# Tidying of names and constants: the scheduler's mixer argument, the semaphore for the Pool engine's initial fills, and where the output-tile split is defined

A Trainium2 kernel in raw Bass, reviewed for correctness before it was run.

## The reference

~~~python
import jax, jax.numpy as jnp
from jax import lax
import numpy as np
D_MODEL = 1024
BATCH = 1
SEQ = 1024
DEPTH = 1
HEAD_DIM = 64
NSA_HEADS = 8
NSA_KV = 2
SWA_HEADS = 8
SWA_KV = 2
SWA_WINDOW = 128
NSA_CMP_LEN = 32
NSA_CMP_STRIDE = 16
NSA_CMP_HIDDEN = 4 * HEAD_DIM
NSA_SEL_LEN = 64
NSA_TOP_N = 16
NSA_WINDOW = 512
BLOCK_Q = 128
SEL_Q_BLOCK = 64
D_FF = 4 * D_MODEL
LN_EPS = 1e-5
NEG_INF = -1e30
FORCE_SCORE = 1e9
NSA_Q = NSA_HEADS * HEAD_DIM
NSA_KVW = NSA_KV * HEAD_DIM
SWA_Q = SWA_HEADS * HEAD_DIM
SWA_KVW = SWA_KV * HEAD_DIM
IN_SIZES = (NSA_Q, NSA_KVW, NSA_KVW, NSA_KVW, NSA_KVW, NSA_KVW, NSA_KVW, 3 * NSA_HEADS, SWA_Q, SWA_KVW, SWA_KVW, D_MODEL, D_MODEL)
IN_COLS = sum(IN_SIZES)
kernel_name = "nsa_swa_sink_hybrid_deepnorm"
def split_offsets():
    offs, acc = [], 0
    for s in IN_SIZES[:-1]:
        acc += s
        offs.append(acc)
    return offs
def layer_norm(x, g, b):
    xf = x.astype(jnp.float32)
    mu = jnp.mean(xf, -1, keepdims=True)
    var = jnp.mean(jnp.square(xf - mu), -1, keepdims=True)
    y = (xf - mu) * lax.rsqrt(var + LN_EPS)
    return (y * g.astype(jnp.float32) + b.astype(jnp.float32)).astype(x.dtype)
def alibi_slopes(n):
    return jnp.exp2(-8.0 * jnp.arange(1, n + 1, dtype=jnp.float32) / n)
def banded_attention(q, k, v, slopes, window, sinks=None):
    B, S, H, dh = q.shape
    G = k.shape[2]
    R = H // G
    nb = S // BLOCK_Q
    nprev = window // BLOCK_Q
    pad = nprev * BLOCK_Q
    def band(z):
        zp = jnp.pad(z, ((0, 0), (pad, 0), (0, 0), (0, 0))).reshape(B, nb + nprev, BLOCK_Q, G, dh)
        return jnp.concatenate([zp[:, i:i + nb] for i in range(nprev + 1)], axis=2)
    kb, vb = band(k), band(v)
    qb = q.reshape(B, nb, BLOCK_Q, G, R, dh)
    scores = jnp.einsum('bnqgrd,bnkgd->bgrnqk', qb, kb).astype(jnp.float32) * (dh ** -0.5)
    blk = jnp.arange(nb)[:, None] * BLOCK_Q
    t = blk + jnp.arange(BLOCK_Q)[None, :]
    s = blk - pad + jnp.arange((nprev + 1) * BLOCK_Q)[None, :]
    dist = t[:, :, None] - s[:, None, :]
    valid = (dist >= 0) & (dist < window) & (s[:, None, :] >= 0)
    scores = scores - slopes.reshape(G, R, 1, 1, 1) * dist
    scores = jnp.where(valid, scores, NEG_INF)
    if sinks is not None:
        sink = jnp.broadcast_to(sinks.astype(jnp.float32).reshape(1, G, R, 1, 1, 1), scores.shape[:-1] + (1,))
        probs = jax.nn.softmax(jnp.concatenate([scores, sink], -1), -1)[..., :-1]
    else:
        probs = jax.nn.softmax(scores, -1)
    out = jnp.einsum('bgrnqk,bnkgd->bnqgrd', probs.astype(v.dtype), vb)
    return out.reshape(B, S, G, R, dh)
def compress_blocks(blocks, pos, w1, w2):
    h = jax.nn.gelu(jnp.einsum('bclgd,ldf->bcgf', blocks + pos[:, None, :], w1))
    return jnp.einsum('bcgf,fd->bcgd', h, w2)
def selection_overlap(n_c, n_sel):
    ci = jnp.arange(n_c)[:, None] * NSA_CMP_STRIDE
    sj = jnp.arange(n_sel)[None, :] * NSA_SEL_LEN
    ov = jnp.minimum(ci + NSA_CMP_LEN, sj + NSA_SEL_LEN) - jnp.maximum(ci, sj)
    return jnp.clip(ov, 0, None).astype(jnp.float32) / NSA_CMP_LEN
def selected_attention(q, k, v, sel, slopes):
    B, S, G, R, dh = q.shape
    k_top = sel.shape[-1]
    nq = S // SEL_Q_BLOCK
    n_keys = k_top * NSA_SEL_LEN
    k_t = k.transpose(0, 2, 1, 3)
    v_t = v.transpose(0, 2, 1, 3)
    bi = jnp.arange(B)[:, None, None]
    gi = jnp.arange(G)[None, :, None]
    offs = jnp.arange(NSA_SEL_LEN)
    scale = dh ** -0.5
    def one_block(args):
        qb, ib, tb = args
        pos = (ib[..., None] * NSA_SEL_LEN + offs).reshape(B, G, -1)
        kg = k_t[bi, gi, pos].reshape(B, G, SEL_Q_BLOCK, n_keys, dh)
        vg = v_t[bi, gi, pos].reshape(B, G, SEL_Q_BLOCK, n_keys, dh)
        sc = jnp.einsum('bqgrd,bgqnd->bgrqn', qb, kg).astype(jnp.float32) * scale
        dist = tb[:, None] - pos.reshape(B, G, 1, SEL_Q_BLOCK, n_keys)
        sc = sc - slopes.reshape(1, G, R, 1, 1) * dist
        p = jax.nn.softmax(jnp.where(dist >= 0, sc, NEG_INF), -1)
        return jnp.einsum('bgrqn,bgqnd->bqgrd', p.astype(vg.dtype), vg)
    qs = q.reshape(B, nq, SEL_Q_BLOCK, G, R, dh).transpose(1, 0, 2, 3, 4, 5)
    ids = sel.reshape(B, G, nq, SEL_Q_BLOCK, k_top).transpose(2, 0, 1, 3, 4)
    ts = jnp.arange(S).reshape(nq, SEL_Q_BLOCK)
    out = lax.map(one_block, (qs, ids, ts))
    return out.transpose(1, 0, 2, 3, 4, 5).reshape(B, S, G, R, dh)
def nsa_attention(q, kc, vc, ks, vs, kw, vw, gates, slopes, pos_k, w1k, w2k, pos_v, w1v, w2v):
    B, S, G, R, dh = q.shape
    scale = dh ** -0.5
    n_c = (S - NSA_CMP_LEN) // NSA_CMP_STRIDE + 1
    n_sel = S // NSA_SEL_LEN
    k_top = min(NSA_TOP_N, n_sel)
    t = jnp.arange(S)
    idx = jnp.arange(n_c)[:, None] * NSA_CMP_STRIDE + jnp.arange(NSA_CMP_LEN)[None, :]
    k_cmp = compress_blocks(kc[:, idx], pos_k, w1k, w2k)
    v_cmp = compress_blocks(vc[:, idx], pos_v, w1v, w2v)
    sc = jnp.einsum('bsgrd,bcgd->bgrsc', q, k_cmp).astype(jnp.float32) * scale
    blk_end = jnp.arange(n_c) * NSA_CMP_STRIDE + NSA_CMP_LEN - 1
    c_valid = blk_end[None, :] <= t[:, None]
    has_block = (t >= NSA_CMP_LEN - 1).astype(jnp.float32)[:, None]
    p_cmp = jax.nn.softmax(jnp.where(c_valid, sc, NEG_INF), -1) * has_block
    o_cmp = jnp.einsum('bgrsc,bcgd->bsgrd', p_cmp.astype(v_cmp.dtype), v_cmp)
    imp = jnp.einsum('bgrsc,cj->bgsj', p_cmp, selection_overlap(n_c, n_sel))
    j = jnp.arange(n_sel)[None, :]
    cur = (t // NSA_SEL_LEN)[:, None]
    forced = (j == 0) | (j == cur) | (j == cur - 1)
    causal = j * NSA_SEL_LEN <= t[:, None]
    imp = jnp.where(forced, FORCE_SCORE, jnp.where(causal, imp, -FORCE_SCORE))
    _, sel = lax.top_k(imp, k_top)
    o_slc = selected_attention(q, ks, vs, sel, slopes)
    o_win = banded_attention(q.reshape(B, S, G * R, dh), kw, vw, slopes, NSA_WINDOW)
    g = jax.nn.sigmoid(gates.astype(jnp.float32)).astype(q.dtype).reshape(B, S, G, R, 3)
    return g[..., 0:1] * o_cmp + g[..., 1:2] * o_slc + g[..., 2:3] * o_win
def hybrid_mixer(u, w_in, pos_k, w1k, w2k, pos_v, w1v, w2v, sinks, w_branch_a, w_branch_b, w_out):
    B, S, _ = u.shape
    q_a, kc, vc, ks, vs, kw, vw, g_a, q_b, k_b, v_b, gate_a, gate_b = jnp.split(u @ w_in, split_offsets(), axis=-1)
    def heads(z, n):
        return z.reshape(B, S, n, HEAD_DIM)
    slopes = alibi_slopes(SWA_HEADS + NSA_HEADS)
    o_a = nsa_attention(q_a.reshape(B, S, NSA_KV, NSA_HEADS // NSA_KV, HEAD_DIM),
                        heads(kc, NSA_KV), heads(vc, NSA_KV), heads(ks, NSA_KV), heads(vs, NSA_KV),
                        heads(kw, NSA_KV), heads(vw, NSA_KV), g_a, slopes[SWA_HEADS:],
                        pos_k, w1k, w2k, pos_v, w1v, w2v)
    o_b = banded_attention(heads(q_b, SWA_HEADS), heads(k_b, SWA_KV), heads(v_b, SWA_KV),
                           slopes[:SWA_HEADS], SWA_WINDOW, sinks)
    y_a = o_a.reshape(B, S, NSA_Q) @ w_branch_a
    y_b = o_b.reshape(B, S, SWA_Q) @ w_branch_b
    merged = jax.nn.sigmoid(gate_a) * y_a + jax.nn.sigmoid(gate_b) * y_b
    return merged @ w_out
def setup_inputs(seed: int = 0) -> dict:
    key = jax.random.key(seed)
    ks = jax.random.split(key, 18)
    beta = (8.0 * DEPTH) ** -0.25
    def nrm(k, shape, scale):
        return jax.random.normal(k, shape, jnp.float32) * scale
    return {
        "x": nrm(ks[0], (BATCH, SEQ, D_MODEL), 1.0),
        "w_in": nrm(ks[1], (DEPTH, D_MODEL, IN_COLS), D_MODEL ** -0.5),
        "cmp_pos_k": nrm(ks[2], (DEPTH, NSA_CMP_LEN, HEAD_DIM), 0.02),
        "cmp_w1_k": nrm(ks[3], (DEPTH, NSA_CMP_LEN, HEAD_DIM, NSA_CMP_HIDDEN), (NSA_CMP_LEN * HEAD_DIM) ** -0.5),
        "cmp_w2_k": nrm(ks[4], (DEPTH, NSA_CMP_HIDDEN, HEAD_DIM), NSA_CMP_HIDDEN ** -0.5),
        "cmp_pos_v": nrm(ks[5], (DEPTH, NSA_CMP_LEN, HEAD_DIM), 0.02),
        "cmp_w1_v": nrm(ks[6], (DEPTH, NSA_CMP_LEN, HEAD_DIM, NSA_CMP_HIDDEN), (NSA_CMP_LEN * HEAD_DIM) ** -0.5),
        "cmp_w2_v": nrm(ks[7], (DEPTH, NSA_CMP_HIDDEN, HEAD_DIM), NSA_CMP_HIDDEN ** -0.5),
        "sink_logits": nrm(ks[8], (DEPTH, SWA_HEADS), 0.5),
        "w_branch_a": nrm(ks[9], (DEPTH, NSA_Q, D_MODEL), beta * NSA_Q ** -0.5),
        "w_branch_b": nrm(ks[10], (DEPTH, SWA_Q, D_MODEL), beta * SWA_Q ** -0.5),
        "w_out": nrm(ks[11], (DEPTH, D_MODEL, D_MODEL), beta * D_MODEL ** -0.5),
        "ln1_g": 1.0 + nrm(ks[12], (DEPTH, D_MODEL), 0.02),
        "ln1_b": nrm(ks[13], (DEPTH, D_MODEL), 0.02),
        "w_up": nrm(ks[14], (DEPTH, D_MODEL, D_FF), D_MODEL ** -0.5),
        "w_down": nrm(ks[15], (DEPTH, D_FF, D_MODEL), beta * D_FF ** -0.5),
        "ln2_g": 1.0 + nrm(ks[16], (DEPTH, D_MODEL), 0.02),
        "ln2_b": nrm(ks[17], (DEPTH, D_MODEL), 0.02),
    }
def reference(x, w_in, cmp_pos_k, cmp_w1_k, cmp_w2_k, cmp_pos_v, cmp_w1_v, cmp_w2_v, sink_logits,
              w_branch_a, w_branch_b, w_out, ln1_g, ln1_b, w_up, w_down, ln2_g, ln2_b):
    alpha = (2.0 * DEPTH) ** 0.25
    h = x
    for l in range(DEPTH):
        mix = hybrid_mixer(h, w_in[l], cmp_pos_k[l], cmp_w1_k[l], cmp_w2_k[l], cmp_pos_v[l], cmp_w1_v[l],
                           cmp_w2_v[l], sink_logits[l], w_branch_a[l], w_branch_b[l], w_out[l])
        h = layer_norm(alpha * h + mix, ln1_g[l], ln1_b[l])
        ff = jnp.square(jax.nn.relu(h @ w_up[l])) @ w_down[l]
        h = layer_norm(alpha * h + ff, ln2_g[l], ln2_b[l])
    return h
_drawn_inputs = setup_inputs
def setup_inputs(seed=0):
    import zlib
    import numpy as np
    out = dict(_drawn_inputs(seed))
    spreads = {}
    factors = {'cmp_pos_k': 8.0,
     'cmp_w1_k': 8.0,
     'cmp_w2_k': 7.933,
     'cmp_pos_v': 8.0,
     'cmp_w1_v': 3.642,
     'sink_logits': 8.0,
     'ln1_g': 2.774,
     'ln2_g': 8.172,
     'ln2_b': 8.219,
     'ln1_b': 6.667}
    for name, (base, spread) in spreads.items():
        noise = np.random.default_rng([zlib.crc32(name.encode()), seed]).standard_normal(out[name].shape)
        drawn = base * np.exp(spread * noise) if base else spread * noise
        out[name] = __import__('jax').numpy.asarray(drawn.astype(out[name].dtype))
    for name, factor in factors.items():
        out[name] = (out[name] * factor).astype(out[name].dtype)
    return out
~~~

## The kernel before

This version passed the check below.

Parts that the change does not touch are left out, as marked.

~~~python
from contextlib import ExitStack
import numpy as np
import concourse.bass as bass
from concourse import mybir
F32 = mybir.dt.float32
F32R = mybir.dt.float32r
ALU = mybir.AluOpType
ACT = mybir.ActivationFunctionType
P = 128
SEQ = 1024
D_MODEL = 1024
HEAD_DIM = 64
HEADS = 8
KV = 2
R = HEADS // KV
CMP_LEN = 32
CMP_STRIDE = 16
CMP_HIDDEN = 4 * HEAD_DIM
SWA_WINDOW = 128
NSA_WINDOW = 512
D_FF = 4 * D_MODEL
LN_EPS = 1e-5
MASKED = 2.0 ** 100
ALPHA = 2.0 ** 0.25
QB = SEQ // P
KT = D_MODEL // P
HALF = 512
CB = 64
CT = CMP_LEN * HEAD_DIM // P
BRANCHES = 3
CHUNK = 2
CHUNKS = D_FF // (CHUNK * P)
KVW = KV * HEAD_DIM
COL_QA = 0
COL_KC = HEADS * HEAD_DIM
COL_VC = COL_KC + KVW
COL_KS = COL_VC + KVW
COL_VS = COL_KS + KVW
COL_KW = COL_VS + KVW
COL_VW = COL_KW + KVW
COL_GA = COL_VW + KVW
COL_QB = COL_GA + BRANCHES * HEADS
COL_KB = COL_QB + HEADS * HEAD_DIM
COL_VB = COL_KB + KVW
COL_GATE_A = COL_VB + KVW
COL_GATE_B = COL_GATE_A + D_MODEL
SLOPES = [2.0 ** (-8.0 * (i + 1) / (2 * HEADS)) for i in range(2 * HEADS)]
GATES = 2 * D_MODEL // P
TURNS = {"swa": 1, "nsa": 3}
PT_RING = 4
EAGER = {"sums": 0.14, "stage_high": -0.22}
HANDOVER = 0.15
GELU_IN = (2.0 / np.pi) ** 0.5
def mixer(u):
    return "swa" if u["kind"] == "swa" else "nsa"
def at_least(engine, sem, count):
    if not (isinstance(count, int) and count <= 0):
        engine.wait_ge(sem, count)
def attention_units():
    units, step, part, seg, block = [], 0, 0, 0, 0
    for kind, g, qb in ([("swa", g, qb) for g in range(KV) for qb in range(QB)]
                        + [(kind, g, qb) for g in range(KV) for qb in range(QB) for kind in ("slc", "wc")]):
        u = {"kind": kind, "g": g, "qb": qb, "step": step, "number": len(units), "parts": [], "blocks": []}
        if kind == "swa":
            first = max(0, qb - SWA_WINDOW // P)
            keys = (qb + 1 - first) * P
            u["parts"] = [[{"r": r, "what": "swa", "key0": first * P, "keys": keys, "score0": 0,
                            "table0": 2 * P - keys, "at": 0}] for r in range(R)]
            u["blocks"] = [("swa", kb, (kb - first) * P) for kb in range(first, qb + 1)]
# ... lines 70 to 74 left out
        else:
            first = max(0, qb - NSA_WINDOW // P)
            keys = (qb + 1 - first) * P
            width = NSA_WINDOW + P
            u["parts"] = [[{"r": r, "what": "cmp", "key0": 0, "keys": CB, "score0": keys,
                            "table0": 0, "at": width},
                           {"r": r, "what": "win", "key0": first * P, "keys": keys, "score0": 0,
                            "table0": width - keys, "at": 0}] for r in range(R)]
            u["blocks"] = [("win", kb, (kb - first) * P) for kb in range(first, qb + 1)] + [("cmp", 0, width)]
        u["part0"], u["seg0"], u["block0"] = part, seg, block
        part += len(u["parts"])
        for segs in u["parts"]:
            for s in segs:
                s["number"], s["column"] = seg, seg - u["seg0"]
                seg += 1
        block += len(u["blocks"])
        u["segs"] = [s for segs in u["parts"] for s in segs]
        u["first_of_step"] = kind != "wc"
        u["last_of_step"] = kind != "slc"
        step += u["last_of_step"]
        units.append(u)
    return units, step, seg, block
def attention_orders(units, mixer, q_free, score_free, block_free):
    def cost(kind, u, i):
        if kind in ("scores", "maxima", "exp", "scale"):
            keys = [s["keys"] for s in u["parts"][i]]
            return {"scores": sum(2 * max(0.11, n / 2400) for n in keys), "maxima": sum(0.07 + n / 960 for n in keys),
                    "exp": sum(0.31 + n / 1200 for n in keys), "scale": sum(0.25 + n / 1200 for n in keys)}[kind]
        return {"stage_high": 0.85, "stage_low": 0.85, "sinks": 0.1, "sums": 0.08, "turn": 0.43, "high": 0.5,
                "low": 0.62, "weigh": 0.43, "out_low": 0.5, "out": 0.7, "split_high": 1.0, "split_low": 1.15,
                "branch_high": 1.0, "branch_low": 1.15,
                "gate_piece": 1.3, "gate_out": 1.1}[kind]
    engines = {"pe": ("weigh", "turn", "scores", "gate_piece"),
               "act": ("split_high", "gate_out", "out_low", "high", "exp", "stage_high"),
               "dve": ("split_low", "out", "low", "sums", "stage_low", "maxima"),
               "pool": ("scale", "sinks")}
    if mixer == "nsa":
        engines = {"pe": ("turn", "weigh", "scores"),
                   "act": ("out_low", "high", "exp", "stage_high", "branch_high"),
                   "dve": ("out", "low", "sums", "maxima", "stage_low", "branch_low"), "pool": ("scale",)}
    steps = [u for u in units if u["first_of_step"]]
    parts = [(u, i) for u in units for i in range(len(u["parts"]))]
    blocks = [(u, i) for u in units for i in range(len(u["blocks"]))]
    swa = [u for u in units if u["kind"] == "swa"]
    ends_of_step = [u for u in units if u["last_of_step"]]
    work = {"stage_high": [(u, 0) for u in steps], "stage_low": [(u, 0) for u in steps],
            "out_low": [(u, 0) for u in ends_of_step], "out": [(u, 0) for u in ends_of_step], "sinks": [(u, 0) for u in swa],
            **{k: parts for k in ("scores", "maxima", "exp", "sums", "scale")},
            **{k: blocks for k in ("turn", "high", "low", "weigh")}, "gate_piece": [(None, n) for n in range(GATES * KT)],
            "gate_out": [(None, b) for b in range(GATES)],
            "split_high": [(None, b) for b in range(GATES + 2)], "split_low": [(None, b) for b in range(GATES + 2)]}
    turns = TURNS[mixer]
    if mixer == "swa":
        ends = {kind: [0.0] * (2 if kind.startswith("split") else 0) for kind in work}
        work = {kind: [x for x in items if x[0] is None or x[0]["kind"] == "swa"] for kind, items in work.items()}
    else:
        ends = {kind: [0.0] * sum(x[0] is None or x[0]["kind"] == "swa" for x in items) for kind, items in work.items()}
        work.update(branch_high=[(None, 0)], branch_low=[(None, 0)])
        ends.update(branch_high=[], branch_low=[])
    def needs(kind, u, i, n):
        if u is None:
            u = {"number": 0, "part0": 0, "parts": [], "block0": 0, "blocks": [], "step": 0, "kind": None}
        return {"stage_high": {"scores": q_free[min(n, len(q_free) - 1)]}, "stage_low": {"stage_high": n + 1},
                "scores": {"stage_low": u["step"] + 1, "maxima": score_free[min(n, len(score_free) - 1)]},
                "maxima": {"scores": n + 1, "turn": block_free[u["number"]]},
                "sinks": {"turn": block_free[u["number"]]},
                "exp": {"maxima": n + 1, "sinks": u["step"] + 1 if u["kind"] == "swa" else 0},
                "sums": {"exp": n + 1}, "scale": {"sums": n + 1},
                "turn": {"scale": u["part0"] + len(u["parts"]), "low": n + 1 - turns}, "high": {"turn": n + 1, "weigh": n + 1 - PT_RING},
                "low": {"high": n + 1}, "weigh": {"low": n + 1, "out": u["step"]},
                "branch_high": {}, "branch_low": {"branch_high": 1},
                "split_high": {"gate_piece": KT * (n - 1)}, "split_low": {"split_high": n + 1},
                "gate_piece": {"split_low": n // KT + 1, "gate_out": n // KT - 1}, "gate_out": {"gate_piece": KT * (n + 1)},
                "out_low": {"weigh": u["block0"] + len(u["blocks"]), "out": n}, "out": {"out_low": n + 1}}[kind]
# ... lines 149 to 167 left out
def layer(nc, x, w_in, pos_k, w1_k, w2_k, pos_v, w1_v, w2_v, sinks, w_branch_a, w_branch_b, w_out,
# ... lines 169 to 174 left out
    def sem(name):
        return ctx.enter_context(nc.semaphore(name))
    ident = sb("ident", 0, [P, P])
    sink_row = sb("sink_row", 0.5625, [P, HEADS])
    sink_neg = sb("sink_neg", 0.59375, [P, HEADS])
# ... lines 180 to 182 left out
    rstd = sb("rstd", 0.9375, [P, 2, 2])
    seen = sb("seen", 1.0, [P, 1])
    posT = sb("posT", 1.125, [P, 2 * CT])
    pos_nat = sb("pos_nat", 1.25, [2 * CT, P])
# ... lines 187 to 199 left out
    t_win = sb("t_win", 205, [P, NSA_WINDOW + P])
    t_cmp = sb("t_cmp", 66, [P, QB, CB])
    p_slc = sb("p_slc", 68, [P, R, SEQ])
    p_wc = sb("p_wc", 84, [P, R, NSA_WINDOW + 2 * P])
    pt_hi, pt_lo, q_st, o_sum, m_neg, row_l, row_s = {}, {}, {}, {}, {}, {}, {}
    for m, pt_at, q_at, small_at in (("swa", 2, 122, 137.5), ("nsa", 96, 112, 118)):
        pt_hi[m] = [sb(f"pt_hi_{m}{i}", pt_at + 4 * i, [P, R, P], F32R) for i in range(PT_RING)]
        pt_lo[m] = [sb(f"pt_lo_{m}{i}", pt_at + 2 + 4 * i, [P, R, P], F32R) for i in range(PT_RING)]
# ... lines 208 to 218 left out
    kcs = [sb(f"kcs{i}", 122 + 4 * i, [P, SEQ]) for i in range(2 * KV)]
    cx = [sb(f"cx{i}", 138 + 8 * i, [P, CT, KV, CB]) for i in range(2)]
    cw1 = [sb(f"cw1{i}", 154 + 16 * i, [P, CT, CMP_HIDDEN]) for i in range(2)]
    cw2k = sb("cw2k", 186, [P, 2, 2, HEAD_DIM])
# ... lines 223 to 247 left out
    g_u = sb("g_u", 198, [P, 2 * 2 * P])
    g_out = sb("g_out", 200, [P, 2, 2, KV, CB])
    vT = sb("vT", 194, [P, SEQ])
    gaT = sb("gaT", 198, [P, SEQ])
    wd_lo = [sb(f"wd_lo{i}", 194 + 4 * i, [P, D_MODEL], F32R) for i in range(2)]
    k_hi["cmp"] = sb("k_hi_cmp", 202, [P, KV, CB], F32R)
    k_lo["cmp"] = sb("k_lo_cmp", 202.5, [P, KV, CB], F32R)
    v_hl["cmp"] = sb("v_hl_cmp", 203, [P, 1, KV, 2 * HEAD_DIM], F32R)
    gate = sb("gate", 204, [P, QB, BRANCHES * HEADS])
    wo_raw = sb("wo_raw", 202, [P, D_MODEL])
    gates_dram = nc.dram_tensor("gates", [2, KT, P, SEQ], F32, kind="Internal").ap()
    sums2 = sb("sums2", 202, [P, QB, 2])
    mv2 = sb("mv2", 202.125, [P, QB, 2])
    rstd2 = sb("rstd2", 202.25, [P, QB, 3])
    squares = sb("squares", 203, [P, D_MODEL])
    ps = ctx.enter_context(nc.psum_tensor("ps", [P, 8, HALF], F32))
    def wide(bank):
        return ps[:, bank:bank + 2, :].rearrange("p a b -> p (a b)")
    def score_row(part):
        first, banks = score_bank[part]
        return ps[:, first:first + banks, :].rearrange("p a b -> p (a b)")
    def tiles(bank):
        return ps[:, bank:bank + 2, :].rearrange("p a (b c) -> p (a b) c", c=P)
    SCORE_BANKS = {"swa": (4, 5), "nsa": (0, 1, 2, 3)}
    TURN_BANKS = {"swa": (6,), "nsa": (4, 5, 6)}
    OUT_BANK = 7
    HIDDEN_BANK, SMALL_BANK = 6, 7
    POS_BANK = 3
    H_BANK = (4, 6, 2, 4, 6, 4, 6, 4)
    Y_BANK = ((0, 2), (4, 6))
    const_ready = sem("const_ready")
    window_masks_ready = sem("window_masks_ready")
    masks_ready = sem("masks_ready")
    pool_step = sem("pool_step")
    small_in = sem("small_in")
    sinks_in = sem("sinks_in")
    cmp_w_in = sem("cmp_w_in")
    x_in = [sem(f"x_in{i}") for i in range(4)]
    x_turned = [sem(f"x_turned{i}") for i in range(2)]
    xh_ready = [sem(f"xh_ready{i}") for i in range(2)]
    xl_ready = [sem(f"xl_ready{i}") for i in range(2)]
    w_loaded = [sem(f"w_loaded{i}") for i in range(2)]
    w_hi_ready = [sem(f"w_hi_ready{i}") for i in range(2)]
    w_lo_ready = [sem(f"w_lo_ready{i}") for i in range(2)]
    product_done = [sem(f"product_done{i}") for i in range(2)]
    product_taken = [sem(f"product_taken{i}") for i in range(2)]
    pos_turned = sem("pos_turned")
    pos_ready = sem("pos_ready")
    kc_ready = sem("kc_ready")
    vc_ready = sem("vc_ready")
    cx_ready = sem("cx_ready")
    hidden_done = sem("hidden_done")
    hidden_copied = sem("hidden_copied")
    tanh_done = sem("tanh_done")
    gelu_step = sem("gelu_step")
# ... lines 303 to 382 left out
    stored = sem("stored")
    units, STEPS, SEGS, BLOCKS = attention_units()
    last_unit_of = {}
    for u in units:
        u["buffer"] = {"swa": f"swa{u['step'] % 2}", "slc": "slc", "wc": "wc"}[u["kind"]]
        before = last_unit_of.get(u["buffer"])
        u["buffer_free"] = before["block0"] + len(before["blocks"]) if before else 0
        last_unit_of[u["buffer"]] = u
    parts_of = [sum(len(u["parts"]) for u in units if u["step"] <= step) for step in range(STEPS)]
    q_free = [0, 0] + parts_of[:STEPS - 2]
    score_bank, scores_free = [], []
    for m, banks in SCORE_BANKS.items():
        holds, at_bank = [(0, 0)] * len(banks), 0
        for u in units:
            for p in u["parts"] if mixer(u) == m else []:
                wanted = -(-max(s["score0"] + s["keys"] for s in p) // HALF)
                at_bank = at_bank % len(banks) + at_bank % wanted
# ... lines 400 to 403 left out
                at_bank += wanted
    orders = {m: attention_orders(units, m, q_free, [parts for parts, _ in scores_free],
                                  [u["buffer_free"] for u in units]) for m in SCORE_BANKS}
    SWA_STEPS = sum(u["kind"] == "swa" for u in units)
    SWA_BLOCKS = sum(len(u["blocks"]) for u in units if u["kind"] == "swa")
    SWA_SEGS = sum(len(u["segs"]) for u in units if u["kind"] == "swa")
# ... lines 410 to 413 left out
    def turn_bank(u, t):
        return TURN_BANKS[mixer(u)][t % TURNS[mixer(u)]]
    def query_scale(u, r):
        return float(np.float32(-HEAD_DIM ** -0.5 / slope(u, {"r": r})))
    def table(u, s):
        if s["what"] == "cmp":
            return t_cmp[:, u["qb"], :]
        t = {"slc": t_slc, "win": t_win, "swa": t_swa}[s["what"]]
        return t[:, s["table0"]:s["table0"] + s["keys"]]
    def heads_out(u):
        return qb_ if u["kind"] == "swa" else qa
    W_COLS = ([COL_QB, COL_QB + P, COL_KB, COL_VB, COL_QB + 2 * P, COL_QB + 3 * P]
              + [col + j * P for j in range(KT) for col in (COL_GATE_A, COL_GATE_B)]
              + [COL_KC, COL_VC] + [COL_QA + j * P for j in range(4)] + [COL_KS, COL_VS, COL_KW, COL_VW, COL_GA])
    GATE_USE = 3
    NSA_USE = GATE_USE + KT
    UP_USE = ((len(W_COLS) + 1) // 2, len(W_COLS) // 2)
    def wait_taken(engine, slot, uses):
        if GATE_USE < uses <= NSA_USE:
            engine.wait_ge(gate_copied[slot], uses - GATE_USE)
        elif uses > 0:
            engine.wait_ge(product_taken[slot], uses if uses <= GATE_USE else uses - KT)
    SHIFTED_BY_POOL = QB - 1
    def columns(w, col):
        return w[0, :, bass.ds(col, P)].rearrange("(k p) c -> p k c", p=P)
    block = ctx.enter_context(nc.Block())
    @block.sync
    def _(sp):
        def load_x(n, slot, tile, loaded, used):
            at_least(sp, used[slot], n)
            sp.dma_start(x_raw[slot][:, :], x[0, bass.ds(tile * P, P), :]).then_inc(loaded[slot], 16)
        def load_w(slot, n, src):
            at_least(sp, w_lo_ready[slot], n)
            sp.dma_start(w_raw[slot][:, :, :], src).then_inc(w_loaded[slot], 16)
        def load_row(slot, n, src):
            at_least(sp, row_lo_ready[slot], n)
            sp.dma_start(row_raw[slot][:, :], src).then_inc(row_loaded[slot], 16)
        def load_block(b):
            load_w(b % 2, b // 2, columns(w_in, W_COLS[b]))
        for t in range(QB):
            if t >= 4:
                sp.wait_ge(x_turned[t % 2], (t - 4) // 2 + 1)
            sp.dma_start(x_first[t % 4][:, :], x[0, t * P:(t + 1) * P, :]).then_inc(x_in[t % 4], 16)
            if t == 3:
# ... lines 458 to 524 left out
        for slot in range(CHUNK):
            load_w(slot, UP_USE[slot] + 1, columns(w_up, (CHUNK + slot) * P))
        sp.wait_ge(ln_done, QB)
        sp.dma_start(ln_g[:, :], ln2_g[0].partition_broadcast(P)).then_inc(ln_in, 16)
        sp.dma_start(ln_b[:, :], ln2_b[0].partition_broadcast(P)).then_inc(ln_in, 16)
        with sp.Fori(0, CHUNKS - 2) as c:
            for slot in range(CHUNK):
                load_w(slot, c + (UP_USE[slot] + 2), columns(w_up, (c * CHUNK + (2 * CHUNK + slot)) * P))
            for slot in range(CHUNK):
                load_row(slot, c + 1, w_down[0, bass.ds((c * CHUNK + (CHUNK + slot)) * P, P), :])
        for slot in range(CHUNK):
            load_row(slot, CHUNKS - 1, w_down[0, ((CHUNKS - 1) * CHUNK + slot) * P:((CHUNKS - 1) * CHUNK + slot + 1) * P, :])
        for t in range(QB):
            if t < SHIFTED_BY_POOL:
                sp.wait_ge(out_ready, t + 1)
            else:
                sp.wait_ge(late_out_ready, t - SHIFTED_BY_POOL + 1)
            sp.dma_start(out[0, t * P:(t + 1) * P, :], acc[:, t, :]).then_inc(stored, 16)
        sp.wait_ge(stored, 16 * QB)
    @block.gpsimd
    def _(pool):
        pool.memset(ident[:, :], 0.0).then_inc(pool_step, 1)
        pool.wait_ge(pool_step, 1)
        pool.affine_select(out=ident[:, :], in_=ident[:, :], pattern=[[-1, P]], compare_op=ALU.not_equal,
                           fill=1.0, base=0, channel_multiplier=1).then_inc(const_ready, 1)
        pool.memset(eps[:, :], LN_EPS).then_inc(const_ready, 1)
        pool.memset(seen[:, :], 1.0).then_inc(pool_step, 1)
        for kind in range(2):
            pool.memset(cx[kind][:, :, :, CB - 1:CB], 0.0).then_inc(pool_step, 1)
        pool.wait_ge(pool_step, 2)
        pool.affine_select(out=seen[:, :], in_=seen[:, :], pattern=[[0, 1]], compare_op=ALU.is_ge,
                           fill=0.0, base=-(CMP_LEN - 1), channel_multiplier=1).then_inc(const_ready, 1)
        for t, back in ((t_swa, P), (t_win, NSA_WINDOW)):
            pool.iota(t[:, :], [[-1, back + P]], base=back, channel_multiplier=1,
                      allow_small_or_imprecise_dtypes=True).then_inc(window_masks_ready, 1)
        for n, (t, back) in enumerate(((t_swa, P), (t_win, NSA_WINDOW))):
            pool.wait_ge(window_masks_ready, 2 + 2 * n)
            pool.affine_select(out=t[:, :], in_=t[:, :], pattern=[[-1, back + P]], compare_op=ALU.is_ge,
                               fill=MASKED, base=back, channel_multiplier=1).then_inc(window_masks_ready, 1)
            pool.wait_ge(window_masks_ready, 3 + 2 * n)
            pool.affine_select(out=t[:, :], in_=t[:, :], pattern=[[1, back + P]], compare_op=ALU.is_gt,
                               fill=MASKED, base=0, channel_multiplier=-1).then_inc(window_masks_ready, 1)
        def place_sinks(u):
            at_least(pool, probs_turned, u["buffer_free"])
            keys = u["parts"][0][0]["keys"]
            pool.tensor_copy(probs(u)[:, :, keys], sink_neg[:, R * u["g"]:R * (u["g"] + 1)]).then_inc(sinks_placed, 1)
        def scale_probs(u, part):
            pool.wait_ge(scale_ready, u["part0"] + part + 1)
            for s in u["parts"][part]:
                row = probs(u)[:, s["r"], s["at"]:s["at"] + s["keys"]]
                gate_col = BRANCHES * (R * u["g"] + s["r"]) + {"cmp": 0, "slc": 1, "win": 2, "swa": 0}[s["what"]]
                pool.tensor_scalar(row, row, row_s[mixer(u)][:, u["number"] % 2, s["column"]:s["column"] + 1],
                                   1.0 if u["kind"] == "swa" else gate[:, u["qb"], gate_col:gate_col + 1],
                                   ALU.mult, ALU.mult).then_inc(probs_ready, 1)
# ... lines 579 to 589 left out
        for kind in range(2):
            for g in range(KV):
                seq = kcs[2 * kind + g][:, :].rearrange("p (c t two) -> p two t c", t=CT // 2, two=2)
                for late in range(2):
                    rows = slice(late * CT // 2, (late + 1) * CT // 2)
                    pos = posT[:, kind * CT + late * CT // 2:kind * CT + (late + 1) * CT // 2]
                    pool.tensor_tensor(cx[kind][:, rows, g, 0:CB - 1], seq[:, 0, :, late:late + CB - 1],
                                       pos.unsqueeze(2).to_broadcast([P, CT // 2, CB - 1]),
                                       ALU.add).then_inc(cx_ready, 1)
        pool.wait_ge(product_done[0], UP_USE[0])
# ... lines 600 to 603 left out
        pool.affine_select(out=t_slc[:, :], in_=t_slc[:, :], pattern=[[-1, SEQ + P]], compare_op=ALU.is_ge,
                           fill=MASKED, base=SEQ, channel_multiplier=1).then_inc(masks_ready, 1)
        pool.affine_select(out=t_cmp[:, :, :], in_=t_cmp[:, :, :], pattern=[[P, QB], [-CMP_STRIDE, CB]],
                           compare_op=ALU.is_ge, fill=MASKED, base=-(CMP_LEN - 1),
                           channel_multiplier=1).then_inc(masks_ready, 1)
# ... lines 609 to 611 left out
        pool.wait_ge(consts_done, 2)
        for what, u, i in orders["nsa"]["pool"]:
            scale_probs(u, i)
        for j in range(KT - 1):
# ... lines 616 to 628 left out
        with pool.Fori(0, CHUNKS) as c:
            for slot in range(CHUNK):
                pool.wait_ge(relu_ready[slot], c + 1)
                pool.wait_ge(ul_ready[slot], c + 1)
                pool.tensor_tensor(usq[slot][:, :], relu[slot][:, :], relu[slot][:, :],
                                   ALU.mult).then_inc(usq_ready[slot], 1)
        for t in range(SHIFTED_BY_POOL):
            pool.wait_ge(scaled2, t + 1)
            pool.tensor_tensor(acc[:, t, :], acc[:, t, :], ln_b[:, :], ALU.add).then_inc(out_ready, 1)
    @block.scalar
    def _(act):
# ... lines 640 to 676 left out
        def stage_queries(u):
            step = u["step"]
            at_least(act, scores_done, q_free[step])
            for r in range(R):
                rows = slice((r % 2) * HEAD_DIM, (r % 2 + 1) * HEAD_DIM)
                act.activation(q_st[mixer(u)][step % 2][rows, r, :],
                               heads_out(u)[rows, 2 * u["g"] + r // 2, u["qb"] * P:(u["qb"] + 1) * P],
                               ACT.Copy, scale=query_scale(u, r)).then_inc(q_hi_ready, 1)
        def exps(u, part):
            p, m = probs(u), mixer(u)
            for s in u["parts"][part]:
                n = u["number"] % 2
# ... lines 689 to 695 left out
        def turned_high(u, i):
            t, m = u["block0"] + i, mixer(u)
            rows = CB if u["blocks"][i][0] == "cmp" else P
            act.wait_ge(probs_turned, t + 1)
            at_least(act, values_done, t - PT_RING + 1)
# ... lines 701 to 703 left out
        def outputs_low(u):
            act.wait_ge(values_done, u["block0"] + len(u["blocks"]))
            at_least(act, o_ready, 2 * u["step"])
            act.activation(o_sum[mixer(u)][0:HEAD_DIM, :, :],
                           ps[HEAD_DIM:P, OUT_BANK, :].rearrange("p (r q) -> p r q", r=R),
                           ACT.Copy).then_inc(o_low_ready, 1)
# ... lines 710 to 718 left out
        def attention(m):
            for n, (what, u, i) in enumerate(orders[m]["act"]):
                if m == "nsa" and n == 2:
                    act.wait_ge(v_turned, 4)
                    act.activation(gate[:, :, :], tiles(4)[:, :, 0:BRANCHES * HEADS], ACT.Sigmoid).then_inc(gate_ready, 1)
# ... lines 724 to 760 left out
        act.activation(k_hi["cmp"][:, :, :], ps[:, SMALL_BANK, 0:P].rearrange("p (g c) -> p g c", g=KV),
                       ACT.Copy).then_inc(cmp_hi_ready, 1)
        act.activation(v_hl["cmp"][0:CB, 0, :, 0:HEAD_DIM],
                       ps[0:CB, SMALL_BANK, P:2 * P].rearrange("p (g d) -> p g d", g=KV),
                       ACT.Copy).then_inc(cmp_hi_ready, 1)
        product_out(vT[:, :], 1, NSA_USE + 3)
# ... lines 767 to 775 left out
        act.wait_ge(product_done[0], UP_USE[0])
        attention("nsa")
        def merge(i, more):
            for slot in range(2):
# ... lines 780 to 881 left out
    def _(dve):
# ... lines 883 to 937 left out
        def maxima(u, part):
# ... lines 939 to 942 left out
            for s in u["parts"][part]:
                c, h = s["column"], R * u["g"] + s["r"]
                start = sink_neg[:, h:h + 1] if u["kind"] == "swa" else 3e38
                dve.tensor_tensor_reduce(out=p[:, s["r"], s["at"]:s["at"] + s["keys"]],
                                         in0=row[:, s["score0"]:s["score0"] + s["keys"]],
                                         in1=table(u, s), scale=slope(u, s), scalar=start, op0=ALU.add, op1=ALU.min,
                                         accum_out=m_neg[mixer(u)][:, u["number"] % 2, c:c + 1]).then_inc(row_max, 1)
        def one_over_sums(u, part):
            n, segs = u["number"] % 2, u["parts"][part]
            dve.wait_ge(exp_done, segs[-1]["number"] + 1)
            cols = slice(segs[0]["column"], segs[-1]["column"] + 1)
            dve.reciprocal(row_s[mixer(u)][:, n, cols], row_l[mixer(u)][:, n, cols]).then_inc(scale_ready, 1)
        def turned_low(u, i):
            t = u["block0"] + i
            rows = CB if u["blocks"][i][0] == "cmp" else P
            dve.wait_ge(pt_hi_ready, t + 1)
            dve.tensor_tensor(pt_lo[mixer(u)][t % PT_RING][0:rows, :, :], ps[0:rows, turn_bank(u, t), :].rearrange("p (r q) -> p r q", r=R),
                              pt_hi[mixer(u)][t % PT_RING][0:rows, :, :], ALU.subtract).then_inc(pt_lo_ready, 1)
        def outputs(u):
            dve.wait_ge(o_low_ready, u["step"] + 1)
            both = ps[0:HEAD_DIM, OUT_BANK, :].rearrange("p (a b q) -> p b a q", b=2, q=P)
            low = o_sum[mixer(u)][0:HEAD_DIM, :, :].rearrange("p (a b) q -> p b a q", b=2)
            for odd in range(2):
                dve.tensor_tensor(heads_out(u)[odd * HEAD_DIM:(odd + 1) * HEAD_DIM, 2 * u["g"]:2 * u["g"] + 2,
# ... lines 967 to 972 left out
        def attention(m):
            for n, (what, u, i) in enumerate(orders[m]["dve"]):
                if m == "nsa" and n == 2:
                    dve.wait_ge(const_ready, 3)
                    dve.wait_ge(gate_ready, 1)
                    cmp_gates = gate[:, 0, :].rearrange("p (h b) -> p h b", b=BRANCHES)[:, :, 0]
                    dve.tensor_scalar(cmp_gates, cmp_gates, seen[:, :], None, ALU.mult).then_inc(consts_done, 1)
                    dve.wait_ge(masks_ready, 4)
                if what == "stage_low":
# ... lines 982 to 1022 left out
        dve.tensor_tensor(k_lo["cmp"][:, :, :], ps[:, SMALL_BANK, 0:P].rearrange("p (g c) -> p g c", g=KV),
                          k_hi["cmp"][:, :, :], ALU.subtract).then_inc(cmp_lo_ready, 1)
        dve.tensor_tensor(v_hl["cmp"][0:CB, 0, :, HEAD_DIM:P],
                          ps[0:CB, SMALL_BANK, P:2 * P].rearrange("p (g d) -> p g d", g=KV),
                          v_hl["cmp"][0:CB, 0, :, 0:HEAD_DIM], ALU.subtract).then_inc(cmp_lo_ready, 1)
        split_w(1, NSA_USE + 4)
        keys_low("win", 0, 2)
# ... lines 1030 to 1035 left out
        values_low("win", 2)
        attention("nsa")
        def merged_heads_low():
            for slot in range(2):
# ... lines 1040 to 1071 left out
        STEPS_OF_NORM = 3
# ... lines 1073 to 1183 left out
    def _(pe):
        def turn_x(t):
            pe.wait_ge(x_in[t % 4], 16 * (t // 4 + 1))
            at_least(pe, xl_ready[t % 2], t // 2)
            for k in range(KT):
                last = pe.transpose(tiles(4 + 2 * (t % 2))[:, k, :], x_first[t % 4][:, k * P:(k + 1) * P], ident[:, :])
            last.then_inc(x_turned[t % 2], 1)
        def product_piece(slot, n, k, hi, lo, taken):
# ... lines 1192 to 1216 left out
        pe.wait_ge(small_in, 32)
        pe.transpose(ps[:, POS_BANK, 0:2 * CT], pos_nat[:, :], ident[0:2 * CT, 0:2 * CT]).then_inc(pos_turned, 1)
        for slot in range(2):
            pe.wait_ge(xl_ready[slot], 2)
# ... lines 1221 to 1233 left out
        def turn_values(src, number, slot, n):
            wait_taken(pe, slot, n + 1)
            at_least(pe, v_lo_ready, 2 * number)
            for k in range(QB):
                last = pe.transpose(tiles(4)[:, k, :], src[:, k * P:(k + 1) * P], ident[:, :])
            last.then_inc(v_turned, 1)
        turn_values(vT, 0, 1, 1)
# ... lines 1241 to 1244 left out
        def scores(u, part):
# ... lines 1246 to 1249 left out
            for s in u["parts"][part]:
                for c, n in in_banks(s["score0"], s["keys"]):
                    for k in (k_hi, k_lo):
                        last = pe.matmul(row[:, s["score0"] + c:s["score0"] + c + n],
                                         q_st[mixer(u)][u["step"] % 2][:, s["r"], :],
                                         k[s["what"]][:, u["g"], s["key0"] + c:s["key0"] + c + n],
                                         start=(k is k_hi), stop=(k is k_lo))
            last.then_inc(scores_done, 1)
        def turn_probs(u, i):
            t = u["block0"] + i
            what, _, at = u["blocks"][i]
            rows = CB if what == "cmp" else P
            pe.wait_ge(probs_ready, u["seg0"] + len(u["segs"]))
            if t == SWA_BLOCKS:
                pe.wait_ge(v_lo_ready, 6)
                pe.wait_ge(gate_ready, 1)
            at_least(pe, pt_lo_ready, t + 1 - TURNS[mixer(u)])
            for r in range(R):
                last = pe.transpose(ps[0:rows, turn_bank(u, t), r * P:(r + 1) * P], probs(u)[:, r, at:at + rows],
                                    ident[:, :])
            last.then_inc(probs_turned, 1)
        def weigh_values(u, i):
            t = u["block0"] + i
            what, kb, _ = u["blocks"][i]
            rows = CB if what == "cmp" else P
            pe.wait_ge(pt_lo_ready, t + 1)
            first = u["first_of_step"] and i == 0
# ... lines 1277 to 1279 left out
            for n, pt in enumerate((pt_hi, pt_lo)):
                last = pe.matmul(ps[:, OUT_BANK, :], v_hl[what][0:rows, kb, u["g"], :],
                                 pt[mixer(u)][t % PT_RING][0:rows, :, :].rearrange("p r q -> p (r q)"),
                                 start=(first and n == 0), stop=(last_block and n == 1))
            last.then_inc(values_done, 1)
        def attention(m):
            for what, u, i in orders[m]["pe"]:
                if what == "scores":
                    scores(u, i)
                elif what == "turn":
                    turn_probs(u, i)
                elif what == "weigh":
                    weigh_values(u, i)
                else:
                    b, k = divmod(i, KT)
                    n = GATE_USE + b // 2
                    product_piece(b % 2, n, k, xh, xl, n)
        pe.wait_ge(kv_lo_ready, 3)
        pe.wait_ge(v_lo_ready, 2)
        attention("swa")
        for i in range(3):
            for slot in range(2):
                project(slot, NSA_USE + i)
        pe.wait_ge(o_ready, 2 * SWA_STEPS)
        pe.wait_ge(row_max, SWA_SEGS)
        pe.wait_ge(pt_lo_ready, SWA_BLOCKS)
        pe.wait_ge(cx_ready, 8)
        pe.wait_ge(pool_step, 4)
        pe.wait_ge(cmp_w_in, 80)
        for kind in range(2):
            for f in range(2):
                col = (2 * kind + f) * P
                for t in range(CT):
                    last = pe.matmul(ps[:, HIDDEN_BANK, col:col + P], cw1[kind][:, t, f * P:(f + 1) * P],
                                     cx[kind][:, t, :, :].rearrange("p g c -> p (g c)"),
                                     start=(t == 0), stop=(t == CT - 1))
        last.then_inc(hidden_done, 1)
        project(0, NSA_USE + 3)
        pe.wait_ge(gelu_ready, 1)
        for f in range(2):
            pe.matmul(ps[:, SMALL_BANK, 0:P], cw2k[:, f, :, :].rearrange("p a d -> p (a d)"),
                      g_out[:, 0, f, :, :].rearrange("p g c -> p (g c)"), start=(f == 0), stop=(f == 1))
        for g in range(KV):
            for f in range(2):
                last = pe.matmul(ps[0:CB, SMALL_BANK, P + g * HEAD_DIM:P + (g + 1) * HEAD_DIM],
                                 g_out[:, 1, f, g, :], cw2v[:, f, :], start=(f == 0), stop=(f == 1))
        last.then_inc(cmp_done, 1)
        project(1, NSA_USE + 3)
        project(0, NSA_USE + 4)
# ... lines 1329 to 1335 left out
        for slot in range(2):
            wait_taken(pe, slot, UP_USE[slot])
        attention("nsa")
        pe.wait_ge(o_ready, 2 * STEPS)
        pe.wait_ge(pt_lo_ready, BLOCKS)
# ... lines 1341 to 1382 left out
        def turn_h(t):
# ... lines 1384 to 1389 left out
            for k in range(KT):
                last = pe.transpose(tiles(H_BANK[t])[:, k, :], acc[:, t, k * P:(k + 1) * P], ident[:, :])
            last.then_inc(h_turned, 1)
        for t in range(QB - 3):
# ... lines 1394 to 1438 left out
_INS = ["x", "w_in", "cmp_pos_k", "cmp_w1_k", "cmp_w2_k", "cmp_pos_v", "cmp_w1_v", "cmp_w2_v", "sink_logits",
        "w_branch_a", "w_branch_b", "w_out", "ln1_g", "ln1_b", "w_up", "w_down", "ln2_g", "ln2_b"]
def kernel(**inputs):
# ... lines 1442 to 1445 left out
    args = [nc.dram_tensor(name, a.shape, mybir.dt.from_np(a.dtype), kind="ExternalInput").ap()
            for name, a in arrays.items()]
    args.append(nc.dram_tensor("out_h", (1, SEQ, D_MODEL), F32, kind="ExternalOutput").ap())
# ... lines 1449 to 1451 left out
~~~

## The change

The change makes the kernel easier to read without altering the program it emits. The argument of `attention_orders` becomes `which`, so that it no longer hides the module's function `mixer(u)`. The semaphore that counts the Pool engine's start-up memsets is named `fills_done` after what it counts. `SHIFTED_BY_POOL` moves up among the module's constants, since it depends only on `QB`.

~~~diff
--- before.py
+++ after.py
@@ -44,8 +44,9 @@
 COL_VB = COL_KB + KVW
 COL_GATE_A = COL_VB + KVW
 COL_GATE_B = COL_GATE_A + D_MODEL
 SLOPES = [2.0 ** (-8.0 * (i + 1) / (2 * HEADS)) for i in range(2 * HEADS)]
+SHIFTED_BY_POOL = QB - 1
 GATES = 2 * D_MODEL // P
 TURNS = {"swa": 1, "nsa": 3}
 PT_RING = 4
 EAGER = {"sums": 0.14, "stage_high": -0.22}
@@ -93,9 +94,9 @@
         u["last_of_step"] = kind != "slc"
         step += u["last_of_step"]
         units.append(u)
     return units, step, seg, block
-def attention_orders(units, mixer, q_free, score_free, block_free):
+def attention_orders(units, which, q_free, score_free, block_free):
     def cost(kind, u, i):
         if kind in ("scores", "maxima", "exp", "scale"):
             keys = [s["keys"] for s in u["parts"][i]]
             return {"scores": sum(2 * max(0.11, n / 2400) for n in keys), "maxima": sum(0.07 + n / 960 for n in keys),
@@ -107,9 +108,9 @@
     engines = {"pe": ("weigh", "turn", "scores", "gate_piece"),
                "act": ("split_high", "gate_out", "out_low", "high", "exp", "stage_high"),
                "dve": ("split_low", "out", "low", "sums", "stage_low", "maxima"),
                "pool": ("scale", "sinks")}
-    if mixer == "nsa":
+    if which == "nsa":
         engines = {"pe": ("turn", "weigh", "scores"),
                    "act": ("out_low", "high", "exp", "stage_high", "branch_high"),
                    "dve": ("out", "low", "sums", "maxima", "stage_low", "branch_low"), "pool": ("scale",)}
     steps = [u for u in units if u["first_of_step"]]
@@ -122,10 +123,10 @@
             **{k: parts for k in ("scores", "maxima", "exp", "sums", "scale")},
             **{k: blocks for k in ("turn", "high", "low", "weigh")}, "gate_piece": [(None, n) for n in range(GATES * KT)],
             "gate_out": [(None, b) for b in range(GATES)],
             "split_high": [(None, b) for b in range(GATES + 2)], "split_low": [(None, b) for b in range(GATES + 2)]}
-    turns = TURNS[mixer]
-    if mixer == "swa":
+    turns = TURNS[which]
+    if which == "swa":
         ends = {kind: [0.0] * (2 if kind.startswith("split") else 0) for kind in work}
         work = {kind: [x for x in items if x[0] is None or x[0]["kind"] == "swa"] for kind, items in work.items()}
     else:
         ends = {kind: [0.0] * sum(x[0] is None or x[0]["kind"] == "swa" for x in items) for kind, items in work.items()}
@@ -277,9 +278,9 @@
     Y_BANK = ((0, 2), (4, 6))
     const_ready = sem("const_ready")
     window_masks_ready = sem("window_masks_ready")
     masks_ready = sem("masks_ready")
-    pool_step = sem("pool_step")
+    fills_done = sem("fills_done")
     small_in = sem("small_in")
     sinks_in = sem("sinks_in")
     cmp_w_in = sem("cmp_w_in")
     x_in = [sem(f"x_in{i}") for i in range(4)]
@@ -432,9 +433,8 @@
         if GATE_USE < uses <= NSA_USE:
             engine.wait_ge(gate_copied[slot], uses - GATE_USE)
         elif uses > 0:
             engine.wait_ge(product_taken[slot], uses if uses <= GATE_USE else uses - KT)
-    SHIFTED_BY_POOL = QB - 1
     def columns(w, col):
         return w[0, :, bass.ds(col, P)].rearrange("(k p) c -> p k c", p=P)
     block = ctx.enter_context(nc.Block())
     @block.sync
@@ -542,17 +542,17 @@
             sp.dma_start(out[0, t * P:(t + 1) * P, :], acc[:, t, :]).then_inc(stored, 16)
         sp.wait_ge(stored, 16 * QB)
     @block.gpsimd
     def _(pool):
-        pool.memset(ident[:, :], 0.0).then_inc(pool_step, 1)
-        pool.wait_ge(pool_step, 1)
+        pool.memset(ident[:, :], 0.0).then_inc(fills_done, 1)
+        pool.wait_ge(fills_done, 1)
         pool.affine_select(out=ident[:, :], in_=ident[:, :], pattern=[[-1, P]], compare_op=ALU.not_equal,
                            fill=1.0, base=0, channel_multiplier=1).then_inc(const_ready, 1)
         pool.memset(eps[:, :], LN_EPS).then_inc(const_ready, 1)
-        pool.memset(seen[:, :], 1.0).then_inc(pool_step, 1)
+        pool.memset(seen[:, :], 1.0).then_inc(fills_done, 1)
         for kind in range(2):
-            pool.memset(cx[kind][:, :, :, CB - 1:CB], 0.0).then_inc(pool_step, 1)
-        pool.wait_ge(pool_step, 2)
+            pool.memset(cx[kind][:, :, :, CB - 1:CB], 0.0).then_inc(fills_done, 1)
+        pool.wait_ge(fills_done, 2)
         pool.affine_select(out=seen[:, :], in_=seen[:, :], pattern=[[0, 1]], compare_op=ALU.is_ge,
                            fill=0.0, base=-(CMP_LEN - 1), channel_multiplier=1).then_inc(const_ready, 1)
         for t, back in ((t_swa, P), (t_win, NSA_WINDOW)):
             pool.iota(t[:, :], [[-1, back + P]], base=back, channel_multiplier=1,
@@ -1303,9 +1303,9 @@
         pe.wait_ge(o_ready, 2 * SWA_STEPS)
         pe.wait_ge(row_max, SWA_SEGS)
         pe.wait_ge(pt_lo_ready, SWA_BLOCKS)
         pe.wait_ge(cx_ready, 8)
-        pe.wait_ge(pool_step, 4)
+        pe.wait_ge(fills_done, 4)
         pe.wait_ge(cmp_w_in, 80)
         for kind in range(2):
             for f in range(2):
                 col = (2 * kind + f) * P
~~~

## The check

The check is the build for the chip, then a run in the instruction-level simulator with its race detector on. The run must end, and the outputs must be finite and agree with the reference within bounds. The ways it can end:

A. it passes
B. a data race: two accesses to the same memory (SBUF, PSUM or DRAM) that nothing orders, a PSUM bank conflict among them
C. a semaphore race: a wait that different increments can meet, or an increment or clear that is not ordered with a wait and can change what the wait sees
D. deadlock or hang: instructions wait on each other for ever, whether the build finds the cycle, the simulator stops, or the run times out
E. NaN or inf turns up in an output or on the way
F. wrong values: finite, but they differ from the reference by more than the check allows
G. a read of memory that was never written or still holds another tile's data, or an access out of bounds
H. the build refuses the kernel: no space, an operand or instruction that the hardware rules do not allow, or a check of the builder such as low-precision accumulation
I. the chip stops the program with an error

## The review, before the run

The change touches three names. Each could alter the instruction stream only through scope, evaluation order or a missed use.

**`mixer` becomes `which` in `attention_orders`.** This is the riskiest edit because a missed use need not raise an error. The module defines `def mixer(u)`. A leftover `mixer == "swa"` inside `attention_orders` would now compare a function with a string and be False without complaint.
- The visible uses are `if which == "nsa":`, `turns = TURNS[which]` and `if which == "swa":`, and all three are renamed.
- `needs` uses the derived `turns`, not the argument. `cost` uses neither.
- The caller passes it by position: `attention_orders(units, m, q_free, ...)`. No keyword `mixer=` breaks.
- No call `mixer(u)` can have stood inside this function before, because a string would have been called.
- The list-scheduling tail (lines 149 to 167) is not shown. A stale comparison there could alter the order of work. The placement of `if m == "nsa" and n == 2` on ScalarE and VectorE depends on that order. The tail can work from `engines`, `work`, `ends`, `needs`, `cost`, `EAGER` and `HANDOVER`, none of which needs the argument again.
- If the tail binds a `which` of its own, no visible harm follows, since every visible read of the argument precedes it.

Elsewhere, `q_st[mixer(u)]`, `pt_lo[mixer(u)]`, `TURN_BANKS[mixer(u)]` and `if mixer(u) == m` sit in `layer`. They always meant the module function.

**`pool_step` becomes `fills_done`.** The semaphore is created at the same place in the sequence, so the number of semaphores does not change. The increments are:
- one for `ident`;
- one for `seen`;
- two for the `cx` memsets, from `for kind in range(2)`.

The total is 4. The waits are 1, before the `affine_select` on `ident`; 2, before the `affine_select` on `seen`; and 4 on TensorE, before the compression matmuls read `cx`. All three are reachable.

The wait at 2 follows the `cx` memsets in Pool's program. It relies on the `seen` memset completing second on the one Pool queue, which is exactly the earlier arrangement. TensorE's wait moves with the rename: `pe.wait_ge(fills_done, 4)`. No clear or second user is visible. A missed use would be a NameError during the build, not a silent change. The new name collides with nothing visible; `consts_done`, `ln_done` and `hidden_done` are distinct.

**`SHIFTED_BY_POOL` at module level.** It stands after `QB = SEQ // P`, so it evaluates to 7, as before.
- The sync engine waits on `out_ready` at 1 to 7 for tiles 0 to 6, then on `late_out_ready` at 1 for tile 7.
- Pool's `for t in range(SHIFTED_BY_POOL)` gives seven `out_ready` increments, one per wait.
- The nested engine functions formerly closed over a local and now read a global of equal value. No assignment is left in `layer` that would make the name local and unbound.

**Memory and PSUM.** No `sb(...)` offset, shape, dtype, bank table or `H_BANK`/`Y_BANK` entry changes. Score banks 0 to 3 for nsa and 4 to 5 for swa, turn banks 4 to 6 and 6, and `OUT_BANK = 7` are as they were. With unchanged orders, every reuse of `pt_hi`, `pt_lo`, `q_st` and the probability buffers keeps its waits. The PSUM `start` flags are untouched.

**Uninitialised reads.** The last compression column `cx[kind][:, :, :, CB - 1:CB]` is still zeroed before use. `seen`, `ident` and `eps` are still filled.

**Numerics.** No arithmetic, scale, mask or dtype is edited, so results should match the version that passed.

The place that deserves the least trust is the unseen tail of `attention_orders`. Even a stale name there would probably change only priorities, since `needs` still constrains each item.

A 0.94, B 0.01, C 0.01, D 0.01, E 0.003, F 0.007, G 0.005, H 0.013, I 0.002

Forecast: A

## The result

The version passed the check.

## Why

The diff changes names and the place of one constant. No instruction's operand, memory offset, bank or wait count is edited. The earlier version passed and this one passed.

**The argument `which`.** `attention_orders` chooses the engine lists and the work lists from this string. Three uses are renamed together: `if which == "nsa":`, `turns = TURNS[which]` and `if which == "swa":`. The call `attention_orders(units, m, q_free, ...)` passes it by position, so no keyword had to follow.

A partial rename would have been dangerous, because `def mixer(u)` exists at module level and a stale name still resolves (these cases were not run):
- `TURNS[mixer]` would raise a KeyError, since the key would be a function.
- `if mixer == "nsa":` would be False without complaint. The nsa pass would keep the swa engine lists, which lack `branch_high` and `branch_low`.
- `if mixer == "swa":` would also be False. The swa call would then take the else branch, which marks the swa items as already ended and adds `branch_high` and `branch_low` to the work, though the swa engine lists lack them.

**The semaphore `fills_done`.** Its increments, in Pool's order, are `ident` (1), `seen` (2) and the two trips of `for kind in range(2)` over `cx` (3 and 4). The waits are `pool.wait_ge(fills_done, 1)`, `pool.wait_ge(fills_done, 2)` and `pe.wait_ge(fills_done, 4)`. The last equals the total, so it is reached and no increment is missing.

The wait for 2 stands after the `cx` memsets, yet it still covers `seen`. Each Pool core finishes its share of one instruction before the next, so a `cx` memset cannot complete on all cores before `seen` has. The wait for 4 keeps the compression matmuls from reading `cx` before column `CB - 1` is zeroed.

Missing one use of the old name would have raised a NameError while the kernel was built. Keeping both semaphores with the increments split between them would have left TensorE's wait for 4 unmet and the run stuck (not run).

**`SHIFTED_BY_POOL`.** It now follows `QB = SEQ // P`, so it is 7, as it was inside `layer`. Pool's last loop gives seven `out_ready` increments. The sync engine waits for 1 to 7 on tiles 0 to 6 and uses `late_out_ready` for tile 7. Placed above `QB`, the constant would have raised a NameError at import (not run).

**What the evidence does not settle.** The pass does not by itself prove that the instruction streams before and after are identical; that is inferred from the diff. The list scheduling after `needs` is not quoted. The pass makes a harmful stale name there unlikely but does not exclude a change of order that happened to be legal.

## On a chip

No run on a chip is shown. By the code, the renamed semaphore and the moved constant ask nothing new of the hardware, so whatever was open for the earlier version stays open, timing-dependent ordering among engines included.

## The review in hindsight

The forecast was right. What decided it was the combination of a scope argument for each name with counts: four increments of `fills_done` against waits for 1, 2 and 4, and 7 for `SHIFTED_BY_POOL`. The review also saw the one trap in the change, that a leftover `mixer == "swa"` would be "False without complaint" because a module function bears the same name.

One step is weaker than it sounds: "Even a stale name there would probably change only priorities, since `needs` still constrains each item." The orders are the lists from which `attention(m)` emits instructions, and `needs` constrains only items that an engine's list contains. A wrong choice of engine lists can leave `branch_high` in none of them, as the visible branches on `which` show. The forecast leaned more on two other points: every use that the code quotes is renamed, and the unseen tail was judged not to need the argument again.

## What to carry to other kernels

When a rename removes a name that hid an outer one, search for stale uses by hand: a leftover still resolves to the outer object, and an equality test of it against a string, as here, can be quietly False. For a renamed semaphore, list every increment and every wait again under the new name and match the totals. For a constant that moves outward, check that it stands after what it is computed from and that no local binding of the same name remains.
